# A change to a kernel

A Trainium2 kernel in Tile. Each change is traced through the code before it is run; then its result is given, and at the end why.

## The inputs

From the reference program:

~~~python
D_MODEL = 2048
BATCH = 1
SEQ = 512
DEPTH = 1
DEC_BATCH = 8
DEC_SEQ = 4
PAST_LEN = 1024
PAGE_SIZE = 128
N_BRANCH = 4
BRANCH_W = D_MODEL // N_BRANCH
CHUNK = 128
A_GROUPS = 4
A_GDIM = BRANCH_W // A_GROUPS
CONV_W = 31
H_C = 4
HD = BRANCH_W // H_C
Q_BLOCK = 128
FORGET_BIAS = 3.0
N_MEM = 256
H_M = 4
HD_M = BRANCH_W // H_M
IN_COLS = 12 * BRANCH_W + H_C + N_BRANCH * D_MODEL
ALPHA = (2 * DEPTH) ** 0.25
BETA = (8 * DEPTH) ** -0.25
LN_EPS = 1e-5
kernel_name = 'hybrid_gated_fox_gmlp_conv_step'
_first_inputs = setup_inputs
_narrow_inputs = setup_inputs
~~~

The reference program's inputs, by name, type and shape:

~~~text
x_prompt: float32 [1, 512, 2048]
x_sample: float32 [8, 4, 2048]
mem_prompt: float32 [1, 256, 2048]
cache_k: float32 [1, 80, 128, 4, 128]
cache_v: float32 [1, 80, 128, 4, 128]
cache_logf: float32 [1, 80, 128, 4]
cache_mem_k: float32 [1, 8, 256, 4, 128]
cache_mem_v: float32 [1, 8, 256, 4, 128]
state_conv: float32 [1, 8, 30, 512]
page_table: int32 [8, 8]
w_in: float32 [1, 2048, 14340]
w_mem_k: float32 [1, 2048, 512]
w_mem_v: float32 [1, 2048, 512]
ln_v_g: float32 [1, 512]
ln_v_b: float32 [1, 512]
w_s: float32 [1, 4, 128, 128]
b_s: float32 [1, 4, 128]
w_dw: float32 [1, 31, 512]
b_dw: float32 [1, 512]
ln_c_g: float32 [1, 512]
ln_c_b: float32 [1, 512]
w_pw: float32 [1, 512, 512]
b_pw: float32 [1, 512]
b_f: float32 [1, 4]
w_branch: float32 [1, 4, 512, 2048]
w_out: float32 [1, 2048, 2048]
ln_g: float32 [1, 2048]
ln_b: float32 [1, 2048]
~~~

## The kernel

This version passes the check below. Parts that the changes do not touch are left out, as marked.

~~~python
from contextlib import ExitStack
import concourse.bass as bass
import concourse.tile as tile
from concourse import mybir
from concourse._compat import with_exitstack
F32 = mybir.dt.float32
F32R = mybir.dt.float32r
I32 = mybir.dt.int32
AF = mybir.ActivationFunctionType
ALU = mybir.AluOpType
AX = mybir.AxisListType
D = 2048
BW = 512
KT = D // 128
HALF = 272
NB = 8
NPG = 8
# ... lines 18 to 21 left out
U_A, V_A, G_A, A_B, B_B, G_B, Q_C, K_C, V_C, F_C = [i * BW for i in range(10)]
G_C = F_C + 4
Q_M = G_C + BW
G_M = Q_M + BW
# ... lines 26 to 57 stand in the diff
        self.before = None
        self.__dict__.update(kw)
@with_exitstack
def hybrid_step(ctx: ExitStack, tc: tile.TileContext, I, O):
    nc = tc.nc
    V, S, G, T, SP = nc.vector, nc.scalar, nc.gpsimd, nc.tensor, nc.sync
    const = ctx.enter_context(tc.tile_pool(name="const", bufs=1))
    big = ctx.enter_context(tc.tile_pool(name="big", bufs=1))
    acc_p = ctx.enter_context(tc.tile_pool(name="acc", bufs=4, space=bass.MemoryType.PSUM))
    ps_p = ctx.enter_context(tc.tile_pool(name="ps", bufs=4, space=bass.MemoryType.PSUM))
# ... lines 68 to 71 left out
    def slot(shape, dt=F32, n="slot"):
        return big.tile(shape, dt, tag="slot", bufs=17, name=nm(n))
    def kt_t(shape, dt=F32, n="kt"):
        return big.tile(shape, dt, tag="kt", bufs=3, name=nm(n))
    def s2(shape, dt=F32, n="s2"):
        return big.tile(shape, dt, tag="s2", bufs=4, name=nm(n))
    def st(shape, dt=F32, n="st"):
        return big.tile(shape, dt, tag="st", bufs=8, name=nm(n))
    def ps():
        return ps_p.tile([128, 512], F32, tag="ps", name=nm("ps"))
# ... lines 82 to 87 left out
    w_out = I["w_out"][0]
# ... lines 89 to 91 left out
    ck = I["cache_k"][0].rearrange("n p h d -> (n p) (h d)")
    cv = I["cache_v"][0].rearrange("n p h d -> (n p) (h d)")
    clf = I["cache_logf"][0].rearrange("n p h -> n (p h)")
    cmk = I["cache_mem_k"][0]
    cmv = I["cache_mem_v"][0]
    side = Side()
# ... lines 98 to 105 left out
    ncv = ct([64, 512], n="ncv")
# ... lines 107 to 114 left out
        G.affine_select(out=out, in_=out, pattern=[[sign, n]], base=0, channel_multiplier=-sign,
                        compare_op=op, fill=fill)
    def consts_first():
        G.memset(ident, 0.0)
        G.affine_select(out=ident, in_=ident, pattern=[[-1, 128]], base=0, channel_multiplier=1,
                        compare_op=ALU.not_equal, fill=1.0)
    def consts_rest():
        pf = st([128, 1], n="pf")
        G.iota(pf, pattern=[[0, 1]], base=0, channel_multiplier=1, allow_small_or_imprecise_dtypes=True)
        G.dma_start(out=idx, in_=I["page_table"].rearrange("b g -> (b g)").partition_broadcast(128))
        V.tensor_scalar(out=idx, in0=idx, scalar1=128.0, scalar2=pf, op0=ALU.mult, op1=ALU.add)
        G.memset(eps, EPS)
        V.memset(bf8, 0.0)
        G.dma_start(out=bf8[0:4], in_=I["b_f"].rearrange("o h -> h o"))
        G.memset(caus, 0.0)
        tri(caus, 128, -1, ALU.is_ge, NEG)
        V.memset(fold, 0.0)
        V.tensor_tensor(out=fold[:, 64:128], in0=ident[:, 0:64], in1=ident[:, 64:128], op=ALU.add)
        iv = ident.rearrange("p (b l h t) -> p l h b t", b=4, l=2, h=4)
        V.tensor_tensor(out=foldg.rearrange("p (h b t) -> p h b t", h=4, b=4), in0=iv[:, 0], in1=iv[:, 1], op=ALU.add)
        G.memset(blku, 1.0)
        tri(blku, 32, 1, ALU.is_ge, 0.0)
        G.affine_select(out=blku, in_=blku, pattern=[[-4, 8], [0, 4]], base=0, channel_multiplier=1,
                        compare_op=ALU.is_ge, fill=0.0)
        for h in range(4):
# ... lines 140 to 155 stand in the diff
        t = big.tile([128, 140], F32, tag="ph", bufs=1, name="wdwc")
        V.tensor_copy(out=t[:, 0:124], in_=b[:, 0:124])
# ... lines 158 to 163 stand in the diff
        a = slot([128, 4, 512], n="xr")
        b = kt_t([16, 2, 512], n="xsr")
        SP.dma_start(out=a, in_=xp[:, kg * 512:(kg + 1) * 512].rearrange("(j p) c -> p j c", p=128))
        SP.dma_start(out=b, in_=xs[:, kg * 512:(kg + 1) * 512].rearrange("(j p) c -> p j c", p=16))
        xraw[kg] = (a, b)
    def split(hi, lo, src):
        S.activation(out=hi, in_=src, func=AF.Copy)
        V.tensor_tensor(out=lo, in0=src, in1=hi.bitcast(F32), op=ALU.subtract)
    def x_make(kg):
        a, b = xraw[kg]
        h = slot([128, 4, 2, HALF], F32R, n="xh")
        l = slot([128, 4, 2, HALF], F32R, n="xl")
# ... lines 176 to 183 left out
    pieces = []
# ... lines 185 to 187 left out
    def std_conv(p):
        p.w = big.tile([128, 2, 4, 256], F32R, tag="whl", bufs=3, name=nm("whl"))
        split(p.w[:, 0], p.w[:, 1], p.raw)
    def std_mm(p):
        mv = p.mov()
        for c in range(2):
            side.step(p.steps)
            if p.first:
                p.st[c] = [accb() for _ in p.halves]
            for k in range(4):
                for wp, mp in ((0, 0), (0, 1), (1, 0)):
                    for i, hf in enumerate(p.halves):
                        T.matmul(out=p.st[c][i][:, 0:HALF], lhsT=p.w[:, wp, k, c * 128:(c + 1) * 128],
                                 rhs=mv[mp][:, k, hf, :],
                                 start=p.first and k == 0 and wp == 0 and mp == 0,
                                 stop=p.last and k == 3 and wp == 1)
    def std_evac(p):
# ... lines 205 to 211 stand in the diff
            p = Piece(src=src[g * 512:(g + 1) * 512], mov=movs[g], first=g == 0, last=g == n - 1, st=s, fn=fn,
                      load=std_load, conv=std_conv, mm=std_mm, halves=halves, steps=steps)
            if g == 0:
                p.before = before
            if after:
                p.after = after[g]
            if p.last:
                def ev(p=p):
                    std_evac(p)
                    if done:
                        done()
                p.evac = ev
            pieces.append(p)
    xmov = [lambda kg=kg: xhl[kg] for kg in range(4)]
    def add_proj(col, fn, done=None, **kw):
        for m in range(2):
            add_pair(w_in[:, col + m * 256:col + (m + 1) * 256], xmov,
                     lambda c, hf, a, m=m: fn(2 * m + c, hf, a), done if m == 1 else None, **kw)
    def tcols(j):
        return j // 2, (j % 2) * 128
    B = {}
    def blk(n):
        B[n] = slot([128, 4, 2, HALF], n=n)
        return B[n]
    def lazy(n):
        return B[n] if n in B else blk(n)
    tasks = {}
    def ev_qc(c, hf, a):
        S.activation(out=lazy("qc")[:, c, hf, :], in_=a, func=AF.Copy, scale=QS)
    def ev_kc(c, hf, a):
        V.tensor_copy(out=lazy("kc")[:, c, hf, :], in_=a)
    def ev_vc(c, hf, a):
        S.activation(out=lazy("vcT")[:, c, hf, :], in_=a, func=AF.Copy)
# ... lines 245 to 256 left out
    def t_kout():
        for j in range(5):
            n = 32 if j == 4 else 128
            b = ps()
            tok_major(B["kc"], j, b)
            s = s2([128, 512], n="ko")
            S.activation(out=s[0:n], in_=b[0:n], func=AF.Copy)
            SP.dma_start(out=O["ks"] if j == 4 else O["kp"][j * 128:(j + 1) * 128], in_=s[0:n])
            yield
    def t_vtok():
        B["vt"] = slot([128, 4, 512], n="vt")
        for j in range(5):
            n = 32 if j == 4 else 128
            b = ps()
            tok_major(B["vcT"], j, b)
            d = vsC if j == 4 else B["vt"][:, j, :]
            V.tensor_copy(out=d, in_=b[0:n])
            SP.dma_start(out=O["vs"] if j == 4 else O["vp"][j * 128:(j + 1) * 128], in_=d)
            yield
# ... lines 276 to 278 left out
    def f_conv(p):
        p.w = big.tile([128, 16, 8], F32R, tag="whl", bufs=3, name=nm("whl"))
        split(p.w[:, :, 0:4], p.w[:, :, 4:8], p.raw)
    def f_mm(p):
        p.acc = [accb(), accb()]
        for kt in range(KT):
            for mp in range(2):
                for hf in range(2):
                    T.matmul(out=p.acc[hf][0:8, 0:HALF], lhsT=p.w[:, kt, :],
                             rhs=xhl[kt // 4][mp][:, kt % 4, hf, :], start=kt == 0 and mp == 0,
                             stop=kt == KT - 1 and mp == 1)
    def f_evac(p):
# ... lines 291 to 297 stand in the diff
            hf, o = tcols(j)
            T.transpose(b[:, j * 8:j * 8 + 8], zf[:, hf, o:o + 128], ident[0:8, 0:8])
        zs = s2([8, 2, 16], n="zs")
        V.tensor_copy(out=zs, in_=zf[:, :, 256:272])
        T.transpose(b[0:32, 32:40], zs.rearrange("p x y -> p (x y)"), ident[0:8, 0:8])
        z, a, e, u, l, m = [st([128, 5, 4], n="f" + k) for k in "zaeulm"]
# ... lines 304 to 309 left out
        V.tensor_scalar(out=a, in0=z, scalar1=-1.0, scalar2=None, op0=ALU.mult)
        V.tensor_tensor(out=a, in0=a, in1=z, op=ALU.max)
        S.activation(out=e, in_=a, func=AF.Exp, scale=-1.0)
        V.tensor_scalar(out=u, in0=e, scalar1=1.0, scalar2=None, op0=ALU.add)
        S.activation(out=l, in_=u, func=AF.Ln)
        yield
        V.tensor_scalar(out=m, in0=u, scalar1=1.0, scalar2=None, op0=ALU.is_equal)
        V.tensor_scalar(out=a, in0=u, scalar1=-1.0, scalar2=None, op0=ALU.add)
        V.tensor_tensor(out=a, in0=a, in1=m, op=ALU.add)
        V.reciprocal(out=a, in_=a)
        V.tensor_tensor(out=l, in0=l, in1=a, op=ALU.mult)
        V.tensor_tensor(out=l, in0=l, in1=m, op=ALU.add)
        V.tensor_tensor(out=l, in0=l, in1=e, op=ALU.mult)
        V.tensor_scalar(out=z, in0=z, scalar1=0.0, scalar2=None, op0=ALU.min)
        V.tensor_tensor(out=lf, in0=z, in1=l, op=ALU.subtract)
# ... lines 325 to 330 left out
        b = ps()
        lv = lf[:, 0:4, :].rearrange("p j h -> p (j h)")
        T.matmul(out=b[:, 0:16], lhsT=tt[:, 0:128], rhs=lv, start=True, stop=True)
        T.matmul(out=b[:, 16:32], lhsT=tt[:, 128:256], rhs=lv, start=True, stop=True)
        tot = st([128, 4, 4], n="tot")
        V.tensor_copy(out=cq.rearrange("p j h -> p (j h)"), in_=b[:, 0:16])
        V.tensor_copy(out=tot.rearrange("p j h -> p (j h)"), in_=b[:, 16:32])
        for j in range(1, 4):
            V.tensor_tensor(out=cq[:, j], in0=cq[:, j], in1=tot[:, j - 1], op=ALU.add)
            if j < 3:
                V.tensor_tensor(out=tot[:, j], in0=tot[:, j], in1=tot[:, j - 1], op=ALU.add)
        yield
        b = ps()
        for j in range(4):
            T.transpose(b[0:4, j * 128:(j + 1) * 128], cq[:, j, :], ident)
        V.tensor_scalar(out=ncT[0:4], in0=b[0:4], scalar1=-1.0, scalar2=None, op0=ALU.mult)
        yield
    def softmax(P, n, groups=1):
        nmx = st([128, 2], n="nmx")
        rs = st([128, 2], n="rs")
        V.tensor_reduce(out=nmx[:, 0:groups], in_=P, axis=AX.X, op=ALU.max, negate=True)
        for g in range(groups):
            S.activation(out=P[:, g], in_=P[:, g], func=AF.Exp, bias=nmx[:, g:g + 1], accum_out=rs[:, g:g + 1])
        V.reciprocal(out=rs[:, 0:groups], in_=rs[:, 0:groups])
        for g in range(groups):
            V.tensor_scalar(out=P[:, g], in0=P[:, g], scalar1=rs[:, g:g + 1], scalar2=None, op0=ALU.mult)
    def t_attn_c():
        q, k, vt = B["qc"], B["kc"], B["vt"]
        jobs = [(h, qt) for h in range(4) for qt in range(4)]
        Ps, PTs = {}, {}
        def st_s(h, qt):
            hf, o = tcols(qt)
            n = (qt + 1) * 128
            b = ps()
            lq = q[:, h, hf, o:o + 128]
            for kh in range(2):
                w = min(n - kh * 256, 256)
                if w > 0:
                    bb = b[:, kh * 256:kh * 256 + w]
                    T.matmul(out=bb, lhsT=lq, rhs=k[:, h, kh, 0:w], start=True, stop=False)
                    T.matmul(out=bb, lhsT=ident[0:32, h:h + 1].to_broadcast([32, 128]),
                             rhs=ncT[:, kh * 256:kh * 256 + w], start=False, stop=True)
            P = s2([128, 512], n="P")
            if qt:
                V.tensor_scalar(out=P[:, 0:n - 128], in0=b[:, 0:n - 128], scalar1=cq[:, qt, h:h + 1], scalar2=None,
                                op0=ALU.add)
            V.scalar_tensor_tensor(out=P[:, n - 128:n], in0=b[:, n - 128:n], scalar=cq[:, qt, h:h + 1], in1=caus,
                                   op0=ALU.add, op1=ALU.add)
            softmax(P[:, 0:n].rearrange("p (g n) -> p g n", g=1), n)
            Ps[h, qt] = P
        def st_t(h, qt):
            n = (qt + 1) * 128
            P = Ps.pop((h, qt))
            b = ps()
            for i in range(qt + 1):
                T.transpose(b[:, i * 128:(i + 1) * 128], P[:, i * 128:(i + 1) * 128], ident)
            PT = s2([128, 512], n="PT")
            S.activation(out=PT[:, 0:n], in_=b[:, 0:n], func=AF.Copy)
            PTs[h, qt] = PT
        def st_v(h, qt):
            hf, o = tcols(qt)
            PT = PTs.pop((h, qt))
            b = ps()
            for i in range(qt + 1):
                T.matmul(out=b[:, 0:128], lhsT=vt[:, i, h * 128:(h + 1) * 128], rhs=PT[:, i * 128:(i + 1) * 128],
                         start=i == 0, stop=i == qt)
            V.tensor_copy(out=q[:, h, hf, o:o + 128], in_=b[:, 0:128])
        n = len(jobs)
        for i in range(n + 2):
            if 0 <= i - 2:
                st_v(*jobs[i - 2])
                yield
            if 0 <= i - 1 < n:
                st_t(*jobs[i - 1])
                yield
            if i < n:
                st_s(*jobs[i])
                yield
    def t_decode(q, npg, load_k, load_v, fox):
        nch = npg // 4 if npg >= 4 else 1
        pc = min(npg, 4)
        nk = pc * 128
        hp = 4 // pc
        S_sb = slot([128, 2, nch, nk], n="S_sb")
        def kchunks():
            for g in range(2):
                for kc in range(nch):
                    for bl in range(4):
                        yield g, kc, bl
# ... lines 420 to 426 stand in the diff
            for i, h in enumerate(hs):
                for hl in range(2):
# ... lines 429 to 440 stand in the diff
                    qv = Qn.rearrange("p (b h y) -> p b h y", b=4, h=4)
                    for h in range(4):
                        src = q[:, h, g, 256:272].rearrange("p (b t) -> p b t", b=4)
                        split(qv[:, :, h, 0:4], qv[:, :, h, 64:68], src)
            kr = loaded.pop(i)
            for h0 in range(0, 4, hp):
                hs = list(range(h0, h0 + hp))
                b = ps()
                for x, h in enumerate(hs):
                    for pg in range(pc):
                        o = x * nk + pg * 128
# ... lines 452 to 469 stand in the diff
        if fox:
            side.finish(tasks["f"])
            cqr = st([128, 1], n="cqr")
            t4 = st([128, 4], n="t4")
            b = ps()
            T.matmul(out=b[:, 0:4], lhsT=expd, rhs=lf[0:32, 4, :], start=True, stop=True)
            V.tensor_tensor(out=t4, in0=b[:, 0:4], in1=mhead, op=ALU.mult)
            V.tensor_reduce(out=cqr, in_=t4, axis=AX.X, op=ALU.add)
            qp = s2([128, 512], n="qp")
            G.memset(qp, 0.0)
# ... lines 480 to 482 left out
            nl = s2([32, 8, 4, 4], n="nl")
            V.tensor_scalar(out=nl, in0=lf[0:32, 4, :].unsqueeze(1).unsqueeze(3).to_broadcast([32, 8, 4, 4]),
                            scalar1=-1.0, scalar2=None, op0=ALU.mult)
            b = ps()
            for h in range(4):
                T.matmul(out=b[:, 0:32], lhsT=qp[:, h * 128:(h + 1) * 128], rhs=B["kc"][:, h, :, 256:272],
# ... lines 489 to 510 left out
            for pg in range(8):
                src = lp[:, :, :, pg].rearrange("p h b -> p b h").unsqueeze(3).to_broadcast([128, 8, 4, 4])
# ... lines 513 to 515 left out
        for kc in range(nch):
            b = ps()
            for g in range(2):
                T.matmul(out=b[:, 0:nk], lhsT=fold[:, 64 * (1 - g):64 * (1 - g) + 128], rhs=S_sb[:, g, kc, :],
                         start=g == 0, stop=g == 1 and not fox)
            if fox:
                for pg in range(4 * kc, 8):
                    i = pg - 4 * kc
                    w = 512 if i > 3 else (i + 1) * 128
                    r = tm[:, 0:512] if i > 3 else tm[:, 512 + (3 - i) * 128:1024]
                    for hl in range(2):
                        T.matmul(out=b[:, 0:w], lhsT=lr[:, hl, pg], rhs=r, start=False, stop=pg == 7 and hl == 1)
                V.tensor_scalar(out=L[:, kc * nk:(kc + 1) * nk], in0=b[:, 0:nk], scalar1=cqr, scalar2=None, op0=ALU.add)
            else:
                V.tensor_copy(out=L[:, kc * nk:(kc + 1) * nk], in_=b[:, 0:nk])
            yield
        softmax(L.rearrange("p (g n) -> p g n", g=1), tot)
        yield
        PT = slot([128, npg, 8, 2, 16], F32R, n="PTs")
        for kc in range(nch):
            b = ps()
            for pg in range(pc):
                o = (kc * pc + pg) * 128
                T.transpose(b[:, pg * 128:(pg + 1) * 128], L[:, o:o + 128], ident)
            bv = b[:, 0:nk].rearrange("p (x y) -> p x y", y=16)
            pv = PT[:, kc * pc:(kc + 1) * pc].rearrange("p g b l y -> p l (g b) y")
            split(pv[:, 0], pv[:, 1], bv)
            yield
        if fox:
            b = ps()
            T.transpose(b[0:32, 0:128], L[:, npg * 128:tot], ident)
            PnT = s2([64, 8, 4, 4], n="PnT")[32:64]
            V.tensor_copy(out=PnT.rearrange("p b h t -> p (b h t)"), in_=b[0:32, 0:128])
# ... lines 549 to 555 stand in the diff
            vh, b, pg = p
            if pg == 0:
                obank[b] = ps()
            for hl in range(2):
                T.matmul(out=obank[b][0:32, :], lhsT=PT[:, pg, b].rearrange("p l y -> p (l y)"), rhs=vh[:, hl, :],
                         start=pg == 0 and hl == 0, stop=pg == npg - 1 and hl == 1)
        def fin(b):
            nonlocal Oall
# ... lines 564 to 569 stand in the diff
                T.matmul(out=b[:, h * 16:(h + 1) * 16], lhsT=Oa[:, h * 128:(h + 1) * 128],
                         rhs=foldg[:, h * 16:(h + 1) * 16], start=True, stop=not fox)
                if fox:
                    T.matmul(out=b[:, h * 16:(h + 1) * 16], lhsT=vsC[:, h * 128:(h + 1) * 128],
                             rhs=PnT[:, 4 * g:4 * g + 4, h, :], start=False, stop=True)
            V.tensor_copy(out=q[:, :, g, 256:272], in_=b[:, 0:64].rearrange("p (h x) -> p h x", h=4))
        for i, (bb, kc) in enumerate(vo):
            if i + 1 < len(vo):
                vl[i + 1] = load_v(*vo[i + 1])
            vr = vl.pop(i)
# ... lines 580 to 596 stand in the diff
    def gather(src, n):
        def ld(b, kc):
            t = slot([128, 4, 512], n=n)
            for pg in range(4):
                j = b * NPG + kc * 4 + pg
                G.indirect_dma_start(out=t[:, pg], out_offset=None, in_=src,
                                     in_offset=bass.IndirectOffsetOnAxis(ap=idx[:, j:j + 1], axis=0))
            return t
        return ld
    def mload(src, n):
        def ld(b, kc):
            t = slot([128, 2, 512], n=n)
            SP.dma_start(out=t, in_=src[b].rearrange("(g p) h d -> p g (h d)", p=128))
            return t
        return ld
    def ev_qm(c, hf, a):
        S.activation(out=lazy("qm")[:, c, hf, :], in_=a, func=AF.Copy, scale=QS)
    mem = {}
    def m_load(p):
        p.raw = big.tile([128, 2, 512], F32, tag="raw", bufs=3, name=nm("raw"))
        SP.dma_start(out=p.raw, in_=p.src.rearrange("(k p) c -> p k c", p=128))
        if p.wi == 0:
            t = s2([128, 2, 256], n="mr")
            SP.dma_start(out=t, in_=memp[:, p.kp * 256:(p.kp + 1) * 256].rearrange("(j p) c -> p j c", p=128))
            mem["r", p.kp] = t
    def m_conv(p):
        p.w = big.tile([128, 2, 2, 512], F32R, tag="whl", bufs=3, name=nm("whl"))
        split(p.w[:, 0], p.w[:, 1], p.raw)
        if p.wi == 0:
            t = mem.pop(("r", p.kp))
            b = ps()
            for k in range(2):
                for j in range(2):
                    T.transpose(b[:, (2 * k + j) * 128:(2 * k + j + 1) * 128], t[:, j, k * 128:(k + 1) * 128], ident)
            m = kt_t([128, 2, 512], F32R, n="mT")
            split(m[:, 0], m[:, 1], b)
            mem["t", p.kp] = m
    def m_mm(p):
        side.step(p.steps)
        m = mem["t", p.kp]
        if p.kp == 0:
            for j in range(2):
                mem["a", p.wi, j] = accb()
        for k in range(2):
            for j in range(2):
                for mp, wp in ((0, 0), (0, 1), (1, 0)):
                    T.matmul(out=mem["a", p.wi, j], lhsT=m[:, mp, (2 * k + j) * 128:(2 * k + j + 1) * 128],
                             rhs=p.w[:, wp, k, :], start=p.kp == 0 and k == 0 and mp == 0 and wp == 0,
                             stop=p.kp == 7 and k == 1 and mp == 1)
        if p.wi == 1:
            mem.pop(("t", p.kp))
    def m_evac(p):
        if p.wi == 0:
            B["mkv"] = slot([128, 2048], n="mkv")
            mem["k"] = [s2([128, 512], n="mk") for _ in range(2)]
            for j in range(2):
                S.activation(out=mem["k"][j], in_=mem["a", 0, j], func=AF.Copy)
                SP.dma_start(out=O["mkp"][j * 128:(j + 1) * 128], in_=mem["k"][j])
        else:
            for j in range(2):
                d = B["mkv"][:, 1024 + j * 512:1024 + (j + 1) * 512]
                V.tensor_copy(out=d, in_=mem["a", 1, j])
                SP.dma_start(out=O["mvp"][j * 128:(j + 1) * 128], in_=d)
            for j in range(2):
                b = ps()
                for h in range(4):
# ... lines 663 to 669 stand in the diff
        Ps, PTs = {}, {}
        def st_s(h, hf):
            b = ps()
            for j in range(2):
                T.matmul(out=b[:, j * 256:(j + 1) * 256], lhsT=q[:, h, hf, j * 128:(j + 1) * 128],
                         rhs=mkv[:, h * 256:(h + 1) * 256], start=True, stop=True)
            P = s2([128, 512], n="P")
            V.tensor_copy(out=P, in_=b)
            softmax(P.rearrange("p (g n) -> p g n", g=2), 256, 2)
            Ps[h, hf] = P
        def st_t(h, hf):
            P = Ps.pop((h, hf))
            b = ps()
            for m in range(2):
                for j in range(2):
                    T.transpose(b[:, (2 * m + j) * 128:(2 * m + j + 1) * 128],
                                P[:, j * 256 + m * 128:j * 256 + (m + 1) * 128], ident)
            PT = s2([128, 512], n="PT")
            S.activation(out=PT, in_=b, func=AF.Copy)
            PTs[h, hf] = PT
        def st_v(h, hf):
            PT = PTs.pop((h, hf))
            b = ps()
            for m in range(2):
                T.matmul(out=b[:, 0:256], lhsT=mkv[:, 1024 + m * 512 + h * 128:1024 + m * 512 + (h + 1) * 128],
                         rhs=PT[:, m * 256:(m + 1) * 256], start=m == 0, stop=m == 1)
            V.tensor_copy(out=q[:, h, hf, 0:256], in_=b[:, 0:256])
        n = len(jobs)
        for i in range(n + 2):
            if 0 <= i - 2:
                st_v(*jobs[i - 2])
                yield
            if 0 <= i - 1 < n:
                st_t(*jobs[i - 1])
                yield
            if i < n:
                st_s(*jobs[i])
                yield
    def ev_gate(n, br, wait=()):
        def fn(c, hf, a):
            if br not in B:
                side.finish(*[tasks[t] for t in wait])
                B[br] = (slot([128, 4, 2, HALF], F32R, n="bh"), slot([128, 4, 2, HALF], F32R, n="bl"))
            sg = s2([128, HALF], n="sg")
            S.activation(out=sg, in_=a, func=AF.Sigmoid)
            V.tensor_tensor(out=sg, in0=a, in1=sg, op=ALU.mult)
            o = B[n][:, c, hf, :]
            G.tensor_tensor(out=sg, in0=sg, in1=o, op=ALU.mult)
            split(B[br][0][:, c, hf, :], B[br][1][:, c, hf, :], sg)
        return fn
    hacc = [None] * 4
    def add_gates(i, br, first, afters=None):
        for m in range(8):
            sgs = {}
            def ev_sig(c, hf, a, sgs=sgs):
                if not sgs:
                    sgs[0] = kt_t([128, 2, 2, HALF], n="gs")
                S.activation(out=sgs[0][:, c, hf, :], in_=a, func=AF.Sigmoid)
            def ev_prod(c, hf, a, sgs=sgs, m=m):
                mt = 2 * m + c
                if hacc[mt // 4] is None:
                    hacc[mt // 4] = slot([128, 4, 2, HALF], n="h")
                hd = hacc[mt // 4][:, mt % 4, hf, :]
                s = sgs[0][:, c, hf, :]
                if first:
                    V.tensor_tensor(out=hd, in0=a, in1=s, op=ALU.mult)
# ... lines 736 to 741 left out
    def ev_va(c, hf, a):
        S.activation(out=lazy("va")[:, c, hf, :], in_=a, func=AF.Gelu_apprx_tanh)
    def ev_ua(c, hf, a):
        S.activation(out=lazy("ua")[:, c, hf, :], in_=a, func=AF.Gelu_apprx_tanh)
    def t_a():
# ... lines 747 to 756 left out
        G.affine_select(out=wr, in_=wr, pattern=[[0, 4], [-1, 128]], base=0, channel_multiplier=1,
                        compare_op=ALU.is_ge, fill=0.0)
        vt = slot([128, 4, 512], n="vta")
# ... lines 760 to 772 left out
        S.activation(out=rstd, in_=mv[:, :, 1], func=AF.Sqrt, bias=eps)
        V.reciprocal(out=rstd, in_=rstd)
# ... lines 775 to 788 left out
        V.tensor_copy(out=wsT, in_=b)
        yield
        rep = s2([128, 32], n="rep")
        V.tensor_copy(out=rep.rearrange("p (b t) -> p b t", b=8), in_=ident[:, 0:4].unsqueeze(1).to_broadcast([128, 8, 4]))
        b = ps()
        T.matmul(out=b[0:32, 0:512], lhsT=rep, rhs=wsT, start=True, stop=True)
        w4 = s2([32, 4, 4], n="w4")
        V.tensor_copy(out=w4, in_=b[0:32, 0:512].rearrange("p (g t) -> p g t", g=4)[:, :, 0:4])
# ... lines 797 to 818 left out
        V.tensor_tensor(out=t, in0=b[:, 0:128].rearrange("p (g b t) -> p g b t", g=4, b=8),
                        in1=bsb[:, :, 0:4].unsqueeze(2).to_broadcast([128, 4, 8, 4]), op=ALU.add)
        uv = u[:, :, :, 256:272]
        V.tensor_tensor(out=uv, in0=t.rearrange("p g (x b) t -> p g x (b t)", x=2), in1=uv, op=ALU.mult)
        yield
    def ev_ab(c, hf, a):
        S.activation(out=lazy("ab")[:, c, hf, :], in_=a, func=AF.Copy)
    def ev_bb(c, hf, a):
# ... lines 827 to 830 left out
        sg = s2([128, HALF], n="sb")
        S.activation(out=sg, in_=a, func=AF.Sigmoid)
        ab = B["ab"][:, c, hf, :]
        V.tensor_tensor(out=B["hb"][:, c, 30 + hf * 256:30 + (hf + 1) * 256], in0=ab[:, 0:256], in1=sg[:, 0:256],
                        op=ALU.mult)
        V.tensor_tensor(out=B["hs"][:, c, 4 * hf:4 * hf + 4, 30:34],
                        in0=ab[:, 256:272].rearrange("p (b t) -> p b t", b=4),
                        in1=sg[:, 256:272].rearrange("p (b t) -> p b t", b=4), op=ALU.mult)
    def t_b():
        hb, hs = B["hb"], B["hs"]
# ... lines 841 to 856 left out
        S.activation(out=o, in_=b[0:30], func=AF.Copy)
# ... lines 858 to 871 left out
        for t in range(4):
            tmp = kt_t([128, 4, 8, 31], n="cvt")
            G.tensor_tensor(out=tmp, in0=hs[:, :, :, t:t + 31],
                            in1=wdw.rearrange("p j c -> p c j").unsqueeze(2).to_broadcast([128, 4, 8, 31]), op=ALU.mult)
            V.tensor_reduce(out=ys[:, :, :, t], in_=tmp, axis=AX.X, op=ALU.add)
# ... lines 877 to 881 left out
        for c in range(4):
            yv = y[:, c, :, 0:256]
            for j in range(31):
                hv = hb[:, c, j:j + 512].rearrange("p (x t) -> p x t", x=2)
                if j == 0:
                    V.tensor_scalar(out=yv, in0=hv, scalar1=wdw[:, 0, c:c + 1], scalar2=cst[:, c:c + 1], op0=ALU.mult,
                                    op1=ALU.add)
# ... lines 889 to 895 stand in the diff
        rs = []
        for hf in range(2):
            yv = y[:, :, hf, :]
            b = ps()
            for c in range(4):
                T.matmul(out=b[:, 0:HALF], lhsT=jn, rhs=y[:, c, hf, :], start=c == 0, stop=c == 3)
            V.tensor_tensor(out=yv, in0=yv, in1=b[:, 0:HALF].unsqueeze(1).to_broadcast([128, 4, HALF]),
                            op=ALU.subtract)
            sq = kt_t([128, 4, HALF], n="sq")
            S.activation(out=sq, in_=yv, func=AF.Square)
            yield
            b = ps()
            for c in range(4):
                T.matmul(out=b[:, 0:HALF], lhsT=jn, rhs=sq[:, c, :], start=c == 0, stop=c == 3)
# ... lines 910 to 915 left out
        for hf in range(2):
# ... lines 917 to 927 left out
    def ev_gb(c, hf, a):
        sg = s2([128, HALF], n="sg")
        S.activation(out=sg, in_=a, func=AF.Sigmoid)
        V.tensor_tensor(out=lazy("gb")[:, c, hf, :], in0=a, in1=sg, op=ALU.mult)
# ... lines 932 to 935 left out
        V.scalar_tensor_tensor(out=o, in0=a, scalar=B["cst"][:, 12 + c:13 + c], in1=B["gb"][:, c, hf, :], op0=ALU.add,
                               op1=ALU.mult)
# ... lines 938 to 945 left out
    hmov = [lambda i=i: hhl[i] for i in range(4)]
    fin = {}
# ... lines 948 to 958 left out
    def ev_out(hf, m):
        def fn(c, _, a):
            if m % 2 == 0 and c == 0:
                fin["y"] = kt_t([128, 4, HALF], n="yT")
            S.activation(out=fin["y"][:, 2 * (m % 2) + c, :], in_=a, func=AF.Copy)
        return fn
    def done_out(hf, m):
        def go():
            if m % 2 == 0:
                return
            q = m // 2
            for j in range(3):
                n = 16 if j == 2 else 128
                b = ps()
                for c in range(4):
                    T.transpose(b[0:n, c * 128:(c + 1) * 128], fin["y"][:, c, j * 128:j * 128 + n], ident)
                x = fin["x", hf][j][0:n, q * 512:(q + 1) * 512]
# ... lines 976 to 982 stand in the diff
            n = 16 if j == 2 else 128
            x = fin["x", hf][j]
            mv = st([128, 2], n="lmv")
            rstd = st([128, 1], n="lr")
            V.bn_aggr(out=mv[0:n], in_=fin["st"][0:n, j])
            S.activation(out=rstd[0:n], in_=mv[0:n, 1:2], func=AF.Sqrt, bias=eps[0:n])
            V.reciprocal(out=rstd[0:n], in_=rstd[0:n])
            for q in range(4):
                xq = x[0:n, q * 512:(q + 1) * 512]
                V.tensor_scalar(out=xq, in0=xq, scalar1=mv[0:n, 0:1], scalar2=rstd[0:n], op0=ALU.subtract, op1=ALU.mult)
                V.tensor_tensor(out=xq, in0=xq, in1=fin["g"][0:n, q * 512:(q + 1) * 512], op=ALU.mult)
                G.tensor_tensor(out=xq, in0=xq, in1=fin["b"][0:n, q * 512:(q + 1) * 512], op=ALU.add)
                yield
            if j == 2:
                SP.dma_start(out=O["ys"][hf * 16:(hf + 1) * 16], in_=x[0:n])
            else:
# ... lines 999 to 1014 stand in the diff
    fp = Piece(load=f_load, conv=f_conv, mm=f_mm)
    fp.evac = lambda: f_evac(fp)
    pieces.append(fp)
# ... lines 1018 to 1038 stand in the diff
    marks["pw"] = len(pieces)
    for m in range(2):
        add_pair(I["w_pw"][0][:, m * 256:(m + 1) * 256], [lambda: B["yhl"]],
                 lambda c, hf, a, m=m: ev_pw(2 * m + c, hf, a))
    add_gates(1, "brB", False, [h_split(0), h_split(1), h_split(2), None])
# ... lines 1044 to 1054 stand in the diff
        marks["out"] + 28: lambda: fin_load(1),
    }
    with tc.manual_schedule():
        consts_first()
        x_load(0)
        pieces[0].load(pieces[0])
        x_load(1)
        pieces[1].load(pieces[1])
        x_load(2)
        pieces[2].load(pieces[2])
        x_make(0)
# ... lines 1066 to 1071 stand in the diff
        for i, p in enumerate(pieces):
            if i and pieces[i - 1].evac:
                pieces[i - 1].evac()
            if i in at:
                at[i]()
            while nconv <= min(i + 2, n - 1):
                pieces[nconv].conv(pieces[nconv])
                nconv += 1
                while nload < min(nconv + 2, n):
                    pieces[nload].load(pieces[nload])
                    nload += 1
            if i < 4 and i:
                x_make(i)
            p.mm(p)
# ... lines 1086 to 1092 stand in the diff
_OUTS = [(1, 512, 2048), (8, 4, 2048),
         (1, 1, 512, 4, 128), (1, 1, 512, 4, 128), (1, 1, 512, 4), (1, 1, 30, 512),
         (1, 1, 256, 4, 128), (1, 1, 256, 4, 128),
         (1, 8, 4, 4, 128), (1, 8, 4, 4, 128), (1, 8, 4, 4), (1, 8, 30, 512), (1, 8, 4, 512)]
def kernel(**inputs):
# ... lines 1098 to 1101 left out
    from concourse.bass_utils import run_bass_kernel_spmd as _run
# ... lines 1103 to 1108 left out
    for i, shape in enumerate(_OUTS):
        outs.append(nc.dram_tensor(f"out_{i}_dram", shape, _mybir.dt.float32, kind="ExternalOutput").ap())
# ... lines 1111 to 1129 left out
~~~

## The check

Each version is built for the chip and then run in the instruction-level simulator with its race detector on. The run must end, and the outputs must be finite and agree with the reference within bounds. A version can fail by a data race, a semaphore race, a deadlock, NaN or inf, wrong values, a read of memory that it has not written, or a refusal by the build. The simulator fills memory that was never written with NaN and refuses most reads of bytes that still belong to an earlier tile. Tile gives a tile its slot at its first write; tiles of one tag take their slots in the order in which the code first writes them, while other ready work may be reordered; a deadlock over slots is found when the kernel is built.

## Change 1, to the kernel above

~~~diff
--- before.py
+++ after.py
@@ -26,32 +26,28 @@
 GATE = G_M + BW
 class Side:
     def __init__(self):
-        self.q = []
-        self.k = 0
-    def add(self, gen):
-        self.q.append(gen)
+        self.q = ([], [])
+    def add(self, gen, chain):
+        self.q[chain].append(gen)
         return gen
-    def _run(self, gen):
+    def _run(self, c):
         try:
-            next(gen)
-            return True
+            next(self.q[c][0])
         except StopIteration:
-            if gen in self.q:
-                self.q.remove(gen)
-            return False
+            self.q[c].pop(0)
     def step(self, n):
-        for _ in range(n):
-            if not self.q:
-                return
-            self.k += 1
-            self._run(self.q[self.k % min(2, len(self.q))])
+        for i in range(max(n)):
+            for c in range(2):
+                if i < n[c] and self.q[c]:
+                    self._run(c)
     def finish(self, *gens):
         for g in gens:
-            while g in self.q:
-                self._run(g)
+            for c in range(2):
+                while g in self.q[c]:
+                    self._run(c)
 class Piece:
     def __init__(self, **kw):
-        self.steps = 2
+        self.steps = (2, 1)
         self.after = None
         self.pre = None
         self.evac = None
@@ -140,16 +136,20 @@
             V.tensor_copy(out=expd.rearrange("p (b h t) -> p h b t", b=8, h=4)[:, h],
                           in_=blku.rearrange("p (b t) -> p b t", b=8))
         V.tensor_reduce(out=mhead, in_=ident.rearrange("p (b h t) -> p h b t", b=8, h=4), axis=AX.XY, op=ALU.add)
+        V.memset(ncv, 0.0)
+    def t_mnew():
         b = ps()
         T.transpose(b[:, 0:32], expd, ident[0:32, 0:32])
         V.tensor_scalar(out=mnew, in0=b[:, 0:32], scalar1=-1.0, scalar2=-NEG, op0=ALU.add, op1=ALU.mult)
-        V.memset(ncv, 0.0)
-    def consts_conv():
+        yield
+    def t_cconv():
         w = s2([124, 128], n="wdwr")
         G.dma_start(out=w, in_=I["w_dw"][0].rearrange("j (c p) -> (j c) p", p=128))
         c = s2([16, 128], n="cstr")
         for i, k in enumerate(("b_dw", "ln_c_g", "ln_c_b", "b_pw")):
             G.dma_start(out=c[4 * i:4 * i + 4], in_=I[k].rearrange("o (c p) -> (o c) p", p=128))
+        for _ in range(4):
+            yield
         b = ps()
         T.transpose(b[:, 0:124], w, ident[0:124, 0:124])
         T.transpose(b[:, 128:144], c, ident[0:16, 0:16])
@@ -158,6 +158,7 @@
         V.tensor_copy(out=t[:, 124:140], in_=b[:, 128:144])
         B["wdw"] = t[:, 0:124].rearrange("p (j c) -> p j c", j=31)
         B["cst"] = t[:, 124:140]
+        yield
     xhl = [None] * 4
     xraw = [None] * 4
     def x_load(kg):
@@ -205,7 +206,7 @@
         for c in range(2):
             for i, hf in enumerate(p.halves):
                 p.fn(c, hf, p.st[c][i][:, 0:HALF])
-    def add_pair(src, movs, fn, done=None, halves=(0, 1), steps=2, before=None, after=None):
+    def add_pair(src, movs, fn, done=None, halves=(0, 1), steps=(2, 1), before=None, after=None):
         s = {}
         n = len(movs)
         for g in range(n):
@@ -291,7 +292,7 @@
         zf = kt_t([8, 2, HALF], n="zf")
         for hf in range(2):
             V.tensor_scalar(out=zf[:, hf, :], in0=p.acc[hf][0:8, 0:HALF], scalar1=bf8, scalar2=None, op0=ALU.add)
-        tasks["f"] = side.add(t_f(zf))
+        tasks["f"] = side.add(t_f(zf), 1)
     def t_f(zf):
         b = ps()
         for j in range(4):
@@ -420,7 +421,7 @@
         order = list(kchunks())
         loaded = {0: load_k(4 * order[0][0] + order[0][2], order[0][1])}
         bank = None
-        pend = None
+        pend = []
         Qs = None
         def qk(p):
             kt, g, bl, hs, bk, _ = p
@@ -429,12 +430,16 @@
                     T.matmul(out=bk[:, 0:nk], lhsT=Qs[:, (bl * 4 + h) * 128:(bl * 4 + h + 1) * 128],
                              rhs=kt[:, hl, i * nk:(i + 1) * nk],
                              start=bl == 0 and h == 0 and hl == 0, stop=bl == 3 and h == 3 and hl == 1)
+        def flush():
+            p = pend.pop(0)
+            qk(p)
+            if p[2] == 3 and 3 in p[3]:
+                V.tensor_copy(out=S_sb[:, p[1], p[5], :], in_=p[4][:, 0:nk])
         for i, (g, kc, bl) in enumerate(order):
             if i + 1 < len(order):
                 g2, kc2, bl2 = order[i + 1]
                 loaded[i + 1] = load_k(4 * g2 + bl2, kc2)
             if bl == 0:
-                bank_new = ps()
                 if kc == 0:
                     Qn = slot([128, 2112], F32R, n="Qs")
                     G.memset(Qn.bitcast(F32), 0.0)
@@ -452,18 +457,18 @@
                         T.transpose(b[:, o:o + 128], kr[:, pg, h * 128:(h + 1) * 128], ident)
                 kt = kt_t([128, 2, 512], F32R, n="KT")
                 split(kt[:, 0], kt[:, 1], b)
-                if pend:
-                    qk(pend)
-                    if bl == 0 and h0 == 0:
-                        V.tensor_copy(out=S_sb[:, pend[1], pend[5], :], in_=pend[4][:, 0:nk])
                 if bl == 0 and h0 == 0:
-                    bank = bank_new
+                    while pend:
+                        flush()
+                    bank = ps()
                     if kc == 0:
                         Qs = Qn
-                pend = (kt, g, bl, hs, bank, kc)
+                elif len(pend) == 2:
+                    flush()
+                pend.append((kt, g, bl, hs, bank, kc))
                 yield
-        qk(pend)
-        V.tensor_copy(out=S_sb[:, 1, nch - 1, :], in_=pend[4][:, 0:nk])
+        while pend:
+            flush()
         yield
         tot = npg * 128 + (32 if fox else 0)
         L = kt_t([128, tot], n="L")
@@ -549,7 +554,7 @@
             yield
         vo = [(b, kc) for b in range(8) for kc in range(nch)]
         vl = {0: load_v(*vo[0])}
-        pend = None
+        pend = []
         obank = {}
         Oall = None
         def pv_mm(p):
@@ -564,6 +569,13 @@
             if b % 4 == 0:
                 Oall = s2([128, 512], n="Oall")
             V.tensor_copy(out=Oall[32 * (b % 4):32 * (b % 4) + 32], in_=obank.pop(b)[0:32, :])
+        def pv_flush():
+            p = pend.pop(0)
+            pv_mm(p)
+            if p[2] == npg - 1:
+                fin(p[1])
+                if p[1] == 3:
+                    final(0, Oall)
         def final(g, Oa):
             b = ps()
             for h in range(4):
@@ -580,17 +592,13 @@
             for pg in range(pc):
                 vh = kt_t([128, 2, 512], F32R, n="vh")
                 S.activation(out=vh[:, 0], in_=vr[:, pg], func=AF.Copy)
-                G.tensor_tensor(out=vh[:, 1], in0=vr[:, pg], in1=vh[:, 0].bitcast(F32), op=ALU.subtract)
-                if pend:
-                    pv_mm(pend)
-                    if pend[2] == npg - 1:
-                        fin(pend[1])
-                        if pend[1] == 3:
-                            final(0, Oall)
-                pend = (vh, bb, kc * pc + pg)
+                V.tensor_tensor(out=vh[:, 1], in0=vr[:, pg], in1=vh[:, 0].bitcast(F32), op=ALU.subtract)
+                pend.append((vh, bb, kc * pc + pg))
+                if len(pend) == 3:
+                    pv_flush()
                 yield
-        pv_mm(pend)
-        fin(7)
+        while pend:
+            pv_flush()
         yield
         final(1, Oall)
         yield
@@ -663,7 +671,7 @@
                     T.transpose(b[:, h * 128:(h + 1) * 128], mem["k"][j][:, h * 128:(h + 1) * 128], ident)
                 V.tensor_copy(out=B["mkv"][:, 0:1024].rearrange("p (h j t) -> p h j t", h=4, j=2)[:, :, j],
                               in_=b.rearrange("p (h t) -> p h t", h=4))
-            tasks["am"] = side.add(t_attn_m())
+            tasks["am"] = side.add(t_attn_m(), 1)
     def t_attn_m():
         q, mkv = B["qm"], B["mkv"]
         jobs = [(h, hf) for h in range(4) for hf in range(2)]
@@ -889,7 +897,8 @@
                 else:
                     V.scalar_tensor_tensor(out=yv, in0=hv, scalar=wdw[:, j, c:c + 1], in1=yv, op0=ALU.mult,
                                            op1=ALU.add)
-                yield
+                if j % 2:
+                    yield
         del B["hb"], B["hs"]
         jn = s2([128, 128], n="jn")
         V.memset(jn, 1.0 / BW)
@@ -976,7 +985,7 @@
                 V.scalar_tensor_tensor(out=x, in0=x, scalar=ALPHA, in1=b[0:n], op0=ALU.mult, op1=ALU.add)
                 V.bn_stats(out=fin["st"][0:n, j, q], in_=x)
             if q == 3:
-                fin["t", hf] = side.add(t_ln(hf))
+                fin["t", hf] = side.add(t_ln(hf), 1)
         return go
     def t_ln(hf):
         for j in range(3):
@@ -999,16 +1008,16 @@
                 SP.dma_start(out=O["yp"][(2 * hf + j) * 128:(2 * hf + j + 1) * 128], in_=x)
             yield
     def qc_done():
-        tasks["dk"] = side.add(t_decode(B["qc"], NPG, gather(ck, "kr"), gather(cv, "vr"), True))
+        tasks["dk"] = side.add(t_decode(B["qc"], NPG, gather(ck, "kr"), gather(cv, "vr"), True), 0)
     def kc_done():
-        tasks["ko"] = side.add(t_kout())
+        tasks["ko"] = side.add(t_kout(), 1)
     def vc_done():
-        tasks["vt"] = side.add(t_vtok())
+        tasks["vt"] = side.add(t_vtok(), 1)
     def c_ready():
         side.finish(tasks["f"], tasks["vt"])
-        tasks["ac"] = side.add(t_attn_c())
+        tasks["ac"] = side.add(t_attn_c(), 1)
     def qm_done():
-        tasks["dm"] = side.add(t_decode(B["qm"], 2, mload(cmk, "mkr"), mload(cmv, "mvr"), False))
+        tasks["dm"] = side.add(t_decode(B["qm"], 2, mload(cmk, "mkr"), mload(cmv, "mvr"), False), 0)
     add_proj(Q_C, ev_qc, qc_done)
     add_proj(K_C, ev_kc, kc_done)
     add_proj(V_C, ev_vc, vc_done)
@@ -1018,21 +1027,21 @@
     add_proj(Q_M, ev_qm)
     for kp in range(8):
         for wi, w in enumerate(("w_mem_k", "w_mem_v")):
-            p = Piece(load=m_load, conv=m_conv, mm=m_mm, wi=wi, kp=kp, src=I[w][0][kp * 256:(kp + 1) * 256], steps=2)
+            p = Piece(load=m_load, conv=m_conv, mm=m_mm, wi=wi, kp=kp, src=I[w][0][kp * 256:(kp + 1) * 256])
             if kp == 7:
                 p.evac = lambda p=p: m_evac(p)
             pieces.append(p)
     marks = {"c_ready": len(pieces) - 16 - 6}
     marks["qm"] = len(pieces) - 16
+    add_proj(V_A, ev_va, lambda: tasks.__setitem__("a", side.add(t_a(), 1)))
+    add_proj(U_A, ev_ua, lambda: B.__setitem__("ua_done", 1))
     add_proj(G_C, ev_gate("qc", "brC", ("dk", "ac")))
     add_gates(2, "brC", True)
-    add_proj(V_A, ev_va, lambda: tasks.__setitem__("a", side.add(t_a())))
-    add_proj(U_A, ev_ua, lambda: B.__setitem__("ua_done", 1))
     add_proj(G_M, ev_gate("qm", "brM", ("dm", "am")))
     add_gates(3, "brM", False)
     marks["conv"] = len(pieces)
     add_proj(A_B, ev_ab)
-    add_proj(B_B, ev_bb, lambda: tasks.__setitem__("b", side.add(t_b())))
+    add_proj(B_B, ev_bb, lambda: tasks.__setitem__("b", side.add(t_b(), 1)))
     add_proj(G_A, ev_gate("ua", "brA", ("a",)))
     add_gates(0, "brA", False)
     add_proj(G_B, ev_gb)
@@ -1044,11 +1053,11 @@
     marks["out"] = len(pieces)
     for hf in range(2):
         for m in range(8):
-            add_pair(w_out[:, m * 256:(m + 1) * 256], hmov, ev_out(hf, m), done_out(hf, m), halves=(hf,), steps=1)
+            add_pair(w_out[:, m * 256:(m + 1) * 256], hmov, ev_out(hf, m), done_out(hf, m), halves=(hf,), steps=(1, 1))
     at = {
         marks["c_ready"]: c_ready,
         marks["qm"]: qm_done,
-        marks["conv"]: consts_conv,
+        marks["conv"]: lambda: side.add(t_cconv(), 1),
         marks["pw"]: lambda: side.finish(tasks["b"]),
         marks["out"]: h_split(3),
         marks["out"] + 1: lambda: fin_load(0),
@@ -1066,6 +1075,7 @@
         pieces[0].conv(pieces[0])
         x_load(3)
         consts_rest()
+        tasks["mn"] = side.add(t_mnew(), 1)
         n = len(pieces)
         nload = 3
         nconv = 1
@@ -1086,7 +1096,7 @@
             if p.after:
                 p.after()
         pieces[-1].evac()
-        side.finish(*list(side.q))
+        side.finish(*[g for q in side.q for g in list(q)])
 _INS = ["x_prompt", "x_sample", "mem_prompt", "cache_k", "cache_v", "cache_logf", "cache_mem_k", "cache_mem_v",
         "state_conv", "page_table", "w_in", "w_mem_k", "w_mem_v", "ln_v_g", "ln_v_b", "w_s", "b_s", "w_dw", "b_dw",
         "ln_c_g", "ln_c_b", "w_pw", "b_pw", "b_f", "w_branch", "w_out", "ln_g", "ln_b"]
~~~

### Trace

1. Hunks in order.
- Side: two queues; `step(n)` takes a pair, `finish` runs the head of whichever chain holds the task.
- `consts_rest`: the `mnew` transpose becomes task `t_mnew` (one `ps` tile).
- `consts_conv` becomes generator `t_cconv`, holding two `s2` tiles over four yields.
- `std`/`add_pair`: steps (2, 1).
- `t_f`, `t_attn_m`, `t_ln` and others are assigned to chain 1; both decodes go to chain 0.
- QK loop: `pend` becomes a list two deep (tag `kt`, 3 slots); `bank` is made after draining.
- PV loop: `vh` is three deep at the flush (tag `kt`), and its low half moves from G to V.
- `t_b` yields every second tap.
- V_A and U_A move ahead of G_C (tag `slot`).
- `t_mnew` is queued; the last `finish` covers both chains.

2. Side. Could `finish` re-enter a running generator? `t_decode` (chain 0) calls `side.finish(tasks["f"])`, and f is on chain 1, so `_run(1)` advances another generator. The pop of index 0 on StopIteration removes the finished head. The printed calls from `c_ready` and `ev_gate` come from the main loop. No re-entry is visible.

3. Does `tasks["f"]` exist when dk asks for it? Pieces: Q_C 0-7, K_C 8-15, V_C 16-23, fp 24, Q_M 25-32, memory 33-48. dk is added at i=8 and gets 2x2 steps per piece: 32 after piece 15, 64 after piece 23. Its QK loop has 2 x 2 x 4 x 4 = 64 yields. `f_mm` takes no step. At i=25 `f_evac` sets the task, then next 65 drains `pend` and next 66 reaches the `finish`. The name exists, with one step to spare.

4. mnew, vsC, ncT. Chain 1 order is mn, ko, vt, f, so finishing f also finishes vt and mn. `mnew` and `vsC` are therefore written before dk's fox part. `t_cconv` precedes `t_b` on chain 1, so `B["wdw"]` exists by then.

5. QK with the `kt` tag. Trip 0: KT0 written, appended. Trip 2: KT2 written with [0,1] pending, KT0 flushed. Trip 3: KT3 takes KT0's slot, whose matmul is already issued. At i=25 `pend` is [62,63] and `zf` takes KT61's slot, flushed in the last trip. This is consistent with 3 slots. The bank copy in `flush` fires at `p[2] == 3 and 3 in p[3]`, the last head group for hp=1 (hs=[3]) and hp=2 (hs=[2,3]). Drain precedes `Qs = Qn`, so the old Q is used for the old bank.

6. PV operands. `V.tensor_tensor(out=vh[:, 1], in0=vr..., in1=vh[:, 0].bitcast(F32))` has SBUF operands from partition 0 and follows the same form as `split`; legal. PV `pv_flush` calls `final(0, Oall)` after fin(3); the closing `final(1, Oall)` follows fin(7). Values look right.

7. PV slots alone. vh_n is written, appended, and vh_{n-2} flushed. vh_3 needs vh_0, flushed at trip 2. With the tag to itself this works. Does anything else use `kt` meanwhile?

8. `m_conv` does: `m = kt_t([128, 2, 512], F32R, n="mT")` for each wi == 0 piece, two pieces ahead. mT of piece 35 is written at i=33, while mT of 33 is read until piece 34's matmuls. So through the steps of pieces 33 to 46 two mT tiles are live, leaving one slot for vh.

9. Where is dk then? After next 65 come H hidden yields (lines 480-515 are partly left out), then 2 + 1 + 2 + 1, so vh_k is made at about next 72 + H + k. Piece 32 ends at next 96, and each memory piece gives only one `side.step`, hence 2 nexts. vh_33 is at next 105 + H: piece 37 for H=0, piece 40 for H=6, and still inside piece 46 up to H=19. A much larger H would be needed to leave the window.

10. Ordinary trip in that window: vh_n needs vh_{n-1}'s slot, released by pv_mm(n-1). That matmul is emitted one step later, after vh_{n+1}'s writes, but on T. T between them holds pv_mm(n-2) and one chain 1 step whose inputs come from an earlier step. T is not stuck, so S and V lag one step and recover. A plain `fin` only adds a pending PSUM bank; old obank, a chain 1 bank and the new obank make 3 of 4.

11. Trip n=33. vh_33's first write, on S, needs the slot of vh_32. Its low half on V waits on S. Then `len(pend) == 3` flushes vh_31, index b=3, pg=7: `pv_mm`, then `fin(3)`, a V copy into `Oall` queued behind vh_33's low half, then `final(0, Oall)`, T matmuls with `lhsT=Oa[...]`, which wait for that copy. pv_mm(32), the only release of vh_32, is emitted in the next trip, behind those matmuls on T.

12. In code order the cycle is: S vh_33 high <- pv_mm(32) on T <- final(0) on T <- fin(3) on V <- V vh_33 low <- S vh_33 high. Neither mT can yield the slot: their last matmuls come later on T, or belong to a later piece. In the previous form `pend` was one deep: at vh_32 the flush issued pv_mm(31) on T before fin and final, so the slot came free ahead of the wait.

13. Can reordering dissolve it? If the fin copy moves ahead of vh_33's low half, yes, since its operand is ready. The code runs inside `with tc.manual_schedule():`, which suggests the written per-engine order is kept. This is the remaining uncertainty.

14. Tag `slot`, 17. With V_A earlier, at about piece 53: 8 x tiles, qc, kc, vt, qm, mkv, va make 14; dm adds two kr tiles, Qn and S_sb, and at g=1 a second Qn. That touches 18 briefly. kr tiles are freed by T transposes and the first Qn by the drain, which does not need the waiting writes, so it may resolve; left-out lines prevent a full count. It is the same kind of risk.

15. Weighing. Values, names and operand rules hold in the printed code, and Tile orders accesses, so races and NaN are unlikely. The earliest fault expected is the slot cycle of step 12 on `kt` in the memory pieces, found at build. A pass would require reordering of the fin copy, or a large H. Forecast: deadlock.

Verdict before the run: it deadlocks (chance of passing: 32 in 100).

### Result

The version deadlocked.

~~~text
DeadlockException: Deadlock detected!
Tile vh498_3870 (needed by I-3871, InstActivation from kernel.py::594) is waiting for a slot of tag 'kt' of pool 'big' (bufs=3); all of that tag's slots are held by mT471_3726, mT488_3818, vh495_3848.
Tile vr548_4131 (needed by I-4134, InstDMACopy from kernel.py::610) is waiting for a slot of tag 'slot' of pool 'big' (bufs=17); all of that tag's slots are held by PTs358_2935, kc148_1234, qc83_560, qm389_3185, vr479_3750, vr494_3835, vr513_3942, vr531_4039, vt315_2665, xh24_106, xh49_256, xh61_359, xh73_462, xl25_107, xl50_257, xl62_360, xl74_463.
If the tiles on a line above must be live at the same time, raise bufs= for their tag or give some of them another tag.
  line 1136, in kernel: with _tile.TileContext(nc) as tc:
~~~

## Trying a fix

Steps 11 and 12 found it: vh498_3870 is vh_33, vh495_3848 is vh_32, and mT471_3726 and mT488_3818 hold the other two 'kt' slots. The 'slot' line follows: vr548_4131 waits behind four V tiles whose conversions are stuck.

~~~diff
--- before.py
+++ after.py
@@ -573,8 +573,8 @@
             p = pend.pop(0)
             pv_mm(p)
+            if p[1:] == (4, 1):
+                final(0, Oall)
             if p[2] == npg - 1:
                 fin(p[1])
-                if p[1] == 3:
-                    final(0, Oall)
         def final(g, Oa):
             b = ps()
~~~

pv_mm(32) and pv_mm(33) now precede final(0) on T, so vh_33 and its low half can finish, then the copy of fin(3). Oall is replaced only by fin(4), also when npg is 2, since final(0) stands before fin. No tile is added. Four PSUM banks just suffice in the recount. Pressure on s2 (PnT, Oall, mr, P, PT) and 17 full slots in the later decode remain the risk. Chance of passing: 64 in 100.

The patched version passed the check.

The run confirms that ordering `final(0, Oall)` behind the flushes of vh_32 and vh_33 removes the slot cycle; it also shows that neither the four PSUM banks nor the pressure on `s2` and `slot` deadlocks the build, though it does not confirm the counts themselves. The patched version was not run on a chip. The patch cures the fault and keeps both pipelines at the changed depth. It gives up the earlier start of `final(0)`, so the first `Oall` keeps its `s2` slot two trips longer. A `pend` one shorter in the PV loop is another place, untested.

## Why change 1 failed

The deciding rule comes from the message: a tile must get one of the `bufs=3` slots of its tag, and a slot is free only after the last use of the tile that holds it. That last use stood on T behind a `final` that waited, through V and S, for the tile asking for the slot. In the earlier kernel `pend` was one deep, so pv_mm(32) was not due behind a `final` that waited on vh_33. The low half of `vh` was also made on G there, so the V copy in `fin` did not queue behind it; the move to V supplied that link of the cycle.

On a chip. The build stops while the instructions are being ordered, so no program exists and nothing reaches a chip.

The trace in hindsight. The forecast was right, and steps 11 and 12 decided it. The result settles step 13's doubt about reordering, and a build that stopped shows H was small enough for the window in step 9. One step is false: step 14 says "That touches 18 briefly", but its own items are 14 plus two kr, S_sb and two Qn, which make 19. That pressure on `slot` did not stop the patched version, which leaves the tag as it was. Steps 9 and 14 rested on left-out lines, step 13 on a guess. Step 10 was incomplete: it left out the `m_mm` matmuls and the `m_conv` transposes that also stand on T between some trips.

To carry over. When a software pipeline is deepened by holding more tiles of a tag, count the other live tiles of that tag and check, engine by engine, that the instruction freeing the next slot is not queued behind one that waits for the tile needing it.
